# A change to a kernel

A Trainium2 kernel in raw Bass. Each change is traced through the code before it is run; then its result is given, and at the end why.

## The inputs

From the reference program:

~~~python
D_MODEL = 1024
BATCH = 1
SEQ = 1024
DEPTH = 2
N_A_LAYERS = DEPTH // 2
N_B_LAYERS = DEPTH - N_A_LAYERS
CONV_WIDTH = 31
N_HEADS = 8
HEAD_DIM = D_MODEL // N_HEADS // 2
V_DIM = 2 * HEAD_DIM
QK_WIDTH = N_HEADS * 2 * HEAD_DIM
V_WIDTH = N_HEADS * V_DIM
D_FF = -(-(8 * D_MODEL) // (3 * 256)) * 256
Q_BLOCK = 128
EPS = 1e-6
kernel_name = "yoco_conformer_diffattn_alibi"
_drawn_inputs = setup_inputs
def setup_inputs(seed: int = 0) -> dict:
    key = jax.random.key(seed)
    ks = iter(jax.random.split(key, 32))
    f32 = jnp.float32
    def nrm(shape, scale):
        return jax.random.normal(next(ks), shape, f32) * scale
    def gain(shape):
        return 1.0 + nrm(shape, 0.02)
    D = D_MODEL
    return {
        "x": nrm((BATCH, SEQ, D), 1.0),
        "conv_norm_g": gain((N_A_LAYERS, D)),
        "pw1_w": nrm((N_A_LAYERS, D, 2 * D), D ** -0.5),
        "pw1_b": nrm((N_A_LAYERS, 2 * D), 0.02),
        "dw_w": nrm((N_A_LAYERS, CONV_WIDTH, D), CONV_WIDTH ** -0.5),
        "dw_b": nrm((N_A_LAYERS, D), 0.02),
        "conv_ln_g": gain((N_A_LAYERS, D)),
        "conv_ln_b": nrm((N_A_LAYERS, D), 0.02),
        "pw2_w": nrm((N_A_LAYERS, D, D), D ** -0.5),
        "pw2_b": nrm((N_A_LAYERS, D), 0.02),
        "kv_norm_g": gain((D,)),
        "w_k": nrm((D, QK_WIDTH), D ** -0.5),
        "w_v": nrm((D, V_WIDTH), D ** -0.5),
        "attn_norm_g": gain((N_B_LAYERS, D)),
        "w_q": nrm((N_B_LAYERS, D, QK_WIDTH), D ** -0.5),
        "lambda_q1": nrm((N_B_LAYERS, HEAD_DIM), 0.1),
        "lambda_k1": nrm((N_B_LAYERS, HEAD_DIM), 0.1),
        "lambda_q2": nrm((N_B_LAYERS, HEAD_DIM), 0.1),
        "lambda_k2": nrm((N_B_LAYERS, HEAD_DIM), 0.1),
        "subln_g": gain((N_B_LAYERS, V_DIM)),
        "w_o": nrm((N_B_LAYERS, V_WIDTH, D), V_WIDTH ** -0.5),
        "ffn_norm_g": gain((DEPTH, D)),
        "ffn_w1": nrm((DEPTH, D, D_FF), D ** -0.5),
        "ffn_w3": nrm((DEPTH, D, D_FF), D ** -0.5),
        "ffn_w2": nrm((DEPTH, D_FF, D), D_FF ** -0.5),
        "final_norm_g": gain((D,)),
    }
def setup_inputs(seed=0):
    import zlib
    import numpy as np
    out = dict(_drawn_inputs(seed))
    spreads = {}
    factors = {'conv_norm_g': 3.462,
     'pw1_b': 2.898,
     'conv_ln_g': 2.968,
     'conv_ln_b': 3.198,
     'kv_norm_g': 4.477,
     'attn_norm_g': 6.401,
     'lambda_k2': 4.003,
     'subln_g': 6.205,
     'ffn_norm_g': 2.88,
     'final_norm_g': 2.812}
    for name, (base, spread) in spreads.items():
        noise = np.random.default_rng([zlib.crc32(name.encode()), seed]).standard_normal(out[name].shape)
        drawn = base * np.exp(spread * noise) if base else spread * noise
        out[name] = __import__('jax').numpy.asarray(drawn.astype(out[name].dtype))
    for name, factor in factors.items():
        out[name] = (out[name] * factor).astype(out[name].dtype)
    return out
~~~

## The kernel

This version passes the check below. Parts that the changes do not touch are left out, as marked.

~~~python
import math
from contextlib import ExitStack
import concourse.bass as bass
from concourse import mybir
F32 = mybir.dt.float32
F32R = mybir.dt.float32r
F16 = mybir.dt.float16
ALU = mybir.AluOpType
ACT = mybir.ActivationFunctionType
AX_X = mybir.AxisListType.X
P = 128
D = 1024
T = 1024
HT = 512
KC = D // P
TB = T // P
# ... lines 17 to 20 left out
HEADS = 8
# ... lines 22 to 29 left out
RING = 4
# ... lines 31 to 49 left out
KB = 1024
X_AT = 0
S_AT = 32 * KB
G_AT = S_AT + 64 * KB
RAW_AT = G_AT + 48 * KB
W_AT = RAW_AT + 8 * KB
# ... lines 56 to 58 left out
def trunk(nc, a, out):
    with ExitStack() as ctx:
# ... lines 61 to 79 left out
        ATh = at("ATh", [P, TB, 2 * P], F32R, G_AT)
# ... lines 81 to 89 left out
        raw = [at(f"raw{r}", [P, KC, P], F32, RAW_AT + r * 4 * KB) for r in range(2)]
        Wh = [at(f"Wh{r}", [P, KC, P], F32R, W_AT + r * 8 * KB) for r in range(RING)]
        Wl = [at(f"Wl{r}", [P, KC, P], F32R, W_AT + r * 8 * KB + 4 * KB) for r in range(RING)]
# ... lines 93 to 98 left out
        ob, rb = vS[:, 0:HT], vS[:, HT:T]
# ... lines 100 to 119 left out
        ps = nc.alloc_psum_tensor("ps", [P, 8, HT], F32)
# ... lines 121 to 124 left out
        x_in = [sem(f"x_in{t}") for t in range(TB)]
# ... lines 126 to 131 left out
        raw_in = [sem(f"raw_in{r}") for r in range(2)]
        raw_ok = sem("raw_ok")
        w_hi = sem("w_hi")
        w_lo = sem("w_lo")
# ... lines 136 to 164 left out
        bias_ok = sem("bias_ok")
        pj_mm = sem("pj_mm")
        pj_ev = sem("pj_ev")
        qk_hi = sem("qk_hi")
        qk_lo = sem("qk_lo")
# ... lines 170 to 174 left out
        tr_mm = sem("tr_mm")
        tr_hi = sem("tr_hi")
# ... lines 177 to 180 left out
        ostd_ok = sem("ostd_ok")
        orec_ok = sem("orec_ok")
        o_ev = sem("o_ev")
        o_hi = sem("o_hi")
        o_lo = sem("o_lo")
        wo_mm = sem("wo_mm")
# ... lines 187 to 195 left out
        def flat(ap):
            return ap.rearrange("p a b -> p (a b)")
        def n_block(turn, s):
            return turn * RING + s + 1
        def n_half(turn, s, hf, off=0):
            return turn * (2 * RING) + (2 * s + hf + 1 - 2 * off)
# ... lines 202 to 217 stand in the diff
            for n, (name, (at0, rows)) in enumerate(VECS.items()):
                src = a[name]
                flat_src = src.rearrange("a (r p) -> (a r) p", p=P) if len(src.shape) == 2 else \
                    src.rearrange("(r p) -> r p", p=P)
                sp.dma_start(vrow[at0:at0 + rows, :], flat_src).then_inc(vec_in, 16)
            sp.dma_start(dwrow[:, :, :], a["dw_w"][0].rearrange("j (c p) -> (j c) p", p=P)
                         .rearrange("(s q) p -> q s p", s=2)).then_inc(vec_in, 16)
            for n, name in enumerate(("lambda_q1", "lambda_k1", "lambda_q2", "lambda_k2")):
                sp.dma_start(lamv[:, n, :], a[name].broadcast_to([P, HD])).then_inc(vec_in, 16)
            xin = a["x"][0].rearrange("(t p) d -> t p d", p=P)
            for t in range(2):
                sp.dma_start(xrow[:, t, :], xin[t]).then_inc(x_in[t], 16)
            def load(turn, s, src, first=False):
                if not first:
                    sp.wait_ge(w_lo, turn * RING + (s - 1))
                sp.dma_start(raw[s % 2][:, 0:src.shape[1], :] if len(src.shape) == 3 else flat(raw[s % 2]),
                             src).then_inc(raw_in[s % 2], 16)
            pw1 = a["pw1_w"][0].rearrange("(k p) n -> p k n", p=P)
            pw2 = a["pw2_w"][0].rearrange("(k p) n -> p k n", p=P)
            def pw1_turn(i, first=False):
                for s in range(RING):
                    c0 = (2 * i + s // 2) * P + (s % 2) * D
                    load(TURN_PW1 + i, s, pw1[:, :, bass.ds(c0, P)], first and s < 2)
                    if first and s == 1:
                        for t in range(2, TB):
                            sp.dma_start(xrow[:, t, :], xin[t]).then_inc(x_in[t], 16)
# ... lines 244 to 246 left out
            with sp.Fori(0, KC // RING) as i:
                for s in range(RING):
                    load(TURN_PW2 + i, s, pw2[:, :, bass.ds((RING * i + s) * P, P)])
            def ffn(layer, turn0):
# ... lines 251 to 253 left out
                def group(g, size, turn):
                    with sp.Fori(0, size // 2) as i:
                        for s in range(RING):
                            c0 = (g * GROUP + 2 * i + s // 2) * P
                            load(turn + i, s, (u3 if s % 2 else u1)[:, :, bass.ds(c0, P)])
                    with sp.Fori(0, KC // RING) as i:
                        for s in range(RING):
                            load(turn + size // 2 + i, s,
                                 u2[:, bass.ds(g * GROUP, size), bass.ds((RING * i + s) * P, P)])
                with sp.Fori(0, GROUPS) as g:
                    group(g, GROUP, turn0 + g * GROUP_TURNS)
                group(GROUPS, REST, turn0 + GROUPS * GROUP_TURNS)
            ffn(0, TURN_FFN0)
            wq = a["w_q"][0].rearrange("(k p) n -> p k n", p=P)
# ... lines 268 to 289 stand in the diff
                sp.dma_start(out[0, t * P:(t + 1) * P, :], yout[:, t, :]).then_inc(stored, 16)
            sp.wait_ge(stored, 16 * TB)
        @block.gpsimd
        def _(pool):
            pool.memset(ident[:, :], 0.0).then_inc(consts, 1)
# ... lines 295 to 299 left out
            def passed(turn, s, gain=None):
                pool.wait_ge(raw_in[s % 2], turn * 32 + 16 * (s // 2 + 1))
                if gain is None:
                    pool.sem_inc(raw_ok, 1)
                else:
                    at0 = VECS[gain][0]
                    g = vec[:, at0:at0 + KC].unsqueeze(2).to_broadcast([P, KC, P])
                    r = raw[s % 2][:, :, :]
# ... lines 308 to 333 left out
            with pool.Fori(0, KC // 2 - 1) as i:
# ... lines 335 to 348 left out
            passed(TURN_FFN0, 0)
            passed(TURN_FFN0, 1)
            sum_squares(2)
            passed(TURN_FFN0, 2)
# ... lines 353 to 369 stand in the diff
                      allow_small_or_imprecise_dtypes=True).then_inc(bias_ok, 1)
            pool.wait_ge(bias_ok, 1)
            pool.tensor_scalar(bt, sc1[:, :], Q_SHIFT / QK_SCALE, 0.0, ALU.mult, ALU.add).then_inc(bias_ok, 1)
            def head_bias(h):
                pool.wait_ge(s_ev, h * (2 * TB) + 2)
                apart(pool)
                pool.wait_ge(bias_ok, 2 * h + 2)
                apart(pool)
                pool.tensor_scalar(bt, bt, 0.5, 0.0, ALU.mult, ALU.add).then_inc(bias_ok, 1)
                pool.wait_ge(bias_ok, 2 * h + 3)
# ... lines 380 to 399 stand in the diff
            sum_squares(4)
            passed(TURN_FFN1, 2)
            passed(TURN_FFN1, 3)
            pass_turns(TURN_FFN1 + 1, FFN_TURNS - 1)
            sum_squares(5)
        @block.scalar
        def _(act):
            def squares(n, k, src):
                act.wait_ge(acc_ok, k + ((KC + 1) * n + 1))
                apart(act)
                act.activation(sq[:, :], src, ACT.Square).then_inc(sq_ok, 1)
            def root(n):
                for hf in range(2):
                    act.wait_ge(var_mm, 2 * n + hf + 1)
                    act.activation(rstd[:, hf * HT:(hf + 1) * HT], ps[:, var_bank[n] + hf, :], ACT.Sqrt, bias=eps,
                                   scale=1.0 / D).then_inc(std_ok, 1)
            def renorm(n, x_base, hi_base, gain, gain_at=0):
                with act.Fori(0, KC) as k:
                    if x_base is not None:
                        act.wait_ge(x_ok, k + (x_base + 1))
                        apart(act)
                    act.activation(Sh[:, k, :], xT[:, k, :], ACT.Copy,
                                   scale=1.0 if gain is None else col(gain, gain_at + k)).then_inc(s_hi, 1)
                    squares(n, k, xT[:, k, :])
                root(n)
            for t in range(TB):
                act.wait_ge(xt_mm, t + 1)
                act.activation(xT[:, :, t * P:(t + 1) * P],
                               ps[:, 2 * (t % 4):2 * (t % 4) + 2, :].rearrange("p b (c q) -> p (b c) q", q=P),
                               ACT.Copy).then_inc(xt_ev, 1)
# ... lines 430 to 433 left out
            act.activation(flat(Wh[0]), flat(raw[0]), ACT.Copy).then_inc(w_hi, 1)
            act.wait_ge(raw_ok, 2)
            act.activation(flat(Wh[1]), flat(raw[1]), ACT.Copy).then_inc(w_hi, 1)
            act.wait_ge(vec_ev, 3)
            act.wait_ge(xt_ev, TB)
            renorm(0, None, 0, "conv_norm_g")
            def pw1_pair(turn, n, cc, next_turn, first=False):
                for s in (0, 1):
                    b = 2 * cc + s + 2
                    if first and b < RING:
                        act.wait_ge(raw_ok, b + 1)
                        act.activation(flat(Wh[b]), flat(raw[b % 2]), ACT.Copy).then_inc(w_hi, 1)
# ... lines 446 to 453 left out
                for j in range(ACT_TAPS):
# ... lines 455 to 464 left out
                    act.activation(dst[:, :], up[:, cc, j:j + T], ACT.Copy,
                                   scale=dw[:, bass.ds(j * KC + n, 1)]).then_inc(prod_ok, 1)
            def w_split(turn, s, off=0):
# ... lines 468 to 470 left out
                act.activation(flat(Wh[s2]), flat(raw[s2 % 2]), ACT.Copy).then_inc(w_hi, 1)
# ... lines 472 to 476 left out
            for hf in range(2):
                act.wait_ge(mean_mm, hf + 1)
                act.activation(mu[:, hf * HT:(hf + 1) * HT], ps[:, hf, :], ACT.Copy, scale=1.0 / D).then_inc(mu_ok, 1)
# ... lines 480 to 483 left out
            with act.Fori(0, KC) as k:
# ... lines 485 to 490 left out
                act.activation(Sh[:, k, :], cv[:, k, :], ACT.Copy).then_inc(s_hi, 1)
# ... lines 492 to 496 left out
            def ffn(layer, turn0):
                off = HEADS * RING * layer
                def group(g, size, turn):
                    with act.Fori(0, size // 2) as i:
                        for cc in range(2):
# ... lines 502 to 507 left out
                            for hf in range(2):
                                act.wait_ge(hid_t, m + (hf + 1))
                                apart(act)
                                act.activation(Gh[:, 2 * i + cc, hf * HT:(hf + 1) * HT], tmp[:, hf, 1, :],
                                               ACT.Copy).then_inc(hid_hi, 1)
# ... lines 513 to 518 left out
                    else:
                        with act.Fori(0, KC // RING) as i:
                            down(i, RING)
                with act.Fori(0, GROUPS) as g:
                    group(g, GROUP, turn0 + g * GROUP_TURNS)
# ... lines 524 to 533 stand in the diff
                    act.wait_ge(s_mm, h * (2 * TB))
                act.activation(Qh[:, :], qS[:, :], ACT.Copy).then_inc(qk_hi, 1)
                act.activation(Kh[:, :], kS[:, :], ACT.Copy).then_inc(qk_hi, 1)
            def exps(h, i, c):
                w = (i + 1) * P
                act.wait_ge(s_ev, h * (2 * TB) + (2 * i + c + 3))
                v = (sc1[:, 0:w] if c else sc0[:, i % 2, 0:w])
                m = 2 * (i % 2) + c
                act.activation(v, v, ACT.Exp, bias=negmax[:, m:m + 1], scale=-1.0,
                               accum_out=rowsum[:, m:m + 1]).then_inc(e_ok, 1)
# ... lines 544 to 556 stand in the diff
            def out_root(h, hf):
                act.wait_ge(ov_mm, h * 2 + (hf + 1))
                act.activation(rb, ps[:, 1, :], ACT.Sqrt, bias=eps, scale=1.0 / P).then_inc(ostd_ok, 1)
            def out_hi(h, hf):
                act.wait_ge(o_ev, h * 2 + (hf + 2))
# ... lines 562 to 606 stand in the diff
            for s in range(2):
                b = TURN_FFN1 * RING + s
                act.wait_ge(raw_ok, b + 1)
                act.activation(flat(Wh[s]), flat(raw[s]), ACT.Copy).then_inc(w_hi, 1)
            act.wait_ge(wo_ev, HEADS * 16 + 1)
            renorm(4, None, 4 * KC, "ffn_norm_g", KC)
            ffn(1, TURN_FFN1)
            with act.Fori(0, KC) as k:
# ... lines 615 to 617 left out
            for t in range(TB):
                act.wait_ge(yt_mm, t + 1)
                act.activation(yout[:, t, :], flat(ps[:, 2 * (t % 4):2 * (t % 4) + 2, :]),
                               ACT.Copy).then_inc(yt_ev, 1)
        @block.vector
        def _(dve):
# ... lines 624 to 627 left out
            def w_lo_of(turn, s):
                t2, s2 = turn + (s + 2) // RING, (s + 2) % RING
                dve.wait_ge(w_hi, n_block(t2, s2))
                dve.tensor_tensor(flat(Wl[s2]), flat(raw[s2 % 2]), flat(Wh[s2]).bitcast(F32),
                                  ALU.subtract).then_inc(w_lo, 1)
            def recip(n):
                for hf in range(2):
                    v = rstd[:, hf * HT:(hf + 1) * HT]
                    dve.wait_ge(std_ok, 2 * n + hf + 1)
                    dve.reciprocal(v, v).then_inc(rstd_ok, 1)
# ... lines 638 to 646 left out
            dve.tensor_copy(vec[:, :], ps[:, 6, 0:NVEC]).then_inc(vec_ev, 1)
            dve.tensor_copy(dw[:, 0:DWR], ps[:, 7, 0:DWR]).then_inc(vec_ev, 1)
            dve.tensor_copy(dw[:, DWR:2 * DWR], ps[:, 7, P:P + DWR]).then_inc(vec_ev, 1)
# ... lines 650 to 659 left out
            for b in range(2):
                dve.wait_ge(w_hi, b + 1)
                dve.tensor_tensor(flat(Wl[b]), flat(raw[b]), flat(Wh[b]).bitcast(F32), ALU.subtract).then_inc(w_lo, 1)
# ... lines 663 to 665 left out
            def pw1_pair(turn, n, cc):
# ... lines 667 to 669 left out
                for hf in range(2):
                    dve.wait_ge(mm, n_half(turn, 2 * cc + 1, hf))
                    r = rstd[:, hf * HT:(hf + 1) * HT]
                    dve.tensor_tensor(tmp[:, hf, 0, :], ps[:, gate + hf, :], r, ALU.mult).then_inc(gate_t, 1)
                    dve.tensor_tensor(tmp[:, hf, 1, :], ps[:, val + hf, :], r, ALU.mult).then_inc(val_t, 1)
# ... lines 675 to 682 left out
                for m in range(DVE_TAPS):
                    j = ACT_TAPS + m
                    wj = dw[:, bass.ds(j * KC + n, 1)]
                    src = up[:, cc, j:j + T]
                    if m == 0:
                        dve.tensor_scalar(o, src, wj, col("dw_b", n), ALU.mult, ALU.add).then_inc(conv_s, 1)
                    else:
                        dve.wait_ge(conv_s, n * DVE_TAPS + m)
                        dve.scalar_tensor_tensor(o, src, wj, o, ALU.mult, ALU.add).then_inc(conv_s, 1)
# ... lines 692 to 720 left out
            def ffn(layer, turn0, x_base):
                off = HEADS * RING * layer
                def group(g, size, turn, last):
# ... lines 724 to 751 left out
                    def down(i, splits):
                        for s in range(RING):
# ... lines 754 to 756 left out
                            for hf in range(2):
                                xs = xT[:, n, hf * HT:(hf + 1) * HT]
                                dve.wait_ge(mm, n_half(turn + size // 2 + i, s, hf, off))
                                ins = dve.tensor_tensor(xs, ps[:, 2 * s + hf, :], xs, ALU.add)
                                if hf:
                                    ins.then_inc(x_ok if last else rel, 1)
                            if last:
                                dve.wait_ge(x_ok, n + (x_base + 1))
                                dve.sem_inc(rel, 1)
                    if layer == 1 and last:
                        for i in range(KC // RING):
                            down(i, RING if i + 1 < KC // RING else RING - 2)
                    else:
                        with dve.Fori(0, KC // RING) as i:
                            down(i, RING)
                with dve.Fori(0, GROUPS) as g:
                    group(g, GROUP, turn0 + g * GROUP_TURNS, False)
                group(GROUPS, REST, turn0 + GROUPS * GROUP_TURNS, True)
# ... lines 775 to 787 stand in the diff
                else:
                    dve.tensor_tensor((kS, vS)[m // 2 - 1][:, cs], ps[:, 0, :], rstd[:, cs],
                                      ALU.mult).then_inc(pj_ev, 1)
            def qk_low(h):
                for n, (lo, hi, st) in enumerate(((Ql, Qh, qS), (Kl, Kh, kS))):
                    dve.wait_ge(qk_hi, h * 2 + (n + 1))
                    dve.tensor_tensor(lo[:, :], st[:, :], hi[:, :].bitcast(F32), ALU.subtract).then_inc(qk_lo, 1)
            def score_rows(h, i, c):
                w = (i + 1) * P
                b0 = (TB - 1 - i) * P
                dve.wait_ge(s_mm, h * (2 * TB) + (2 * i + c + 1))
                if c and i:
                    dve.wait_ge(a_ok, h * TB + i)
                apart(dve)
                m = 2 * (i % 2) + c
                dve.tensor_tensor_reduce(sc1[:, 0:w] if c else sc0[:, i % 2, 0:w],
                                         flat(ps[:, 2 + 2 * c:4 + 2 * c, :])[:, 0:w], bias[:, b0:b0 + w],
                                         -QK_SCALE / Q_SHIFT, 3e38, ALU.add, ALU.min, negmax[:, m:m + 1]).then_inc(s_ev, 1)
            def att_weights(h, i):
                w = (i + 1) * P
                p0 = sc0[:, i % 2, 0:w]
                m = 2 * (i % 2)
                dve.wait_ge(e_ok, h * (2 * TB) + (2 * i + 2))
                dve.reciprocal(rrow, rowsum[:, m:m + 2]).then_inc(att_s, 1)
                dve.wait_ge(att_s, h * ATT_STEPS + (3 * i + 1))
                dve.tensor_tensor(rlam, rrow[:, 1:2], neg_lam, ALU.mult).then_inc(att_s, 1)
                dve.wait_ge(att_s, h * ATT_STEPS + (3 * i + 2))
                dve.tensor_scalar(sc1[:, 0:w], sc1[:, 0:w], rlam, None, ALU.mult).then_inc(att_s, 1)
                dve.wait_ge(att_s, h * ATT_STEPS + (3 * i + 3))
                dve.scalar_tensor_tensor(p0, p0, rrow[:, 0:1], sc1[:, 0:w], ALU.mult, ALU.add).then_inc(a_ok, 1)
            def v_low(h, n):
                dve.wait_ge(tr_hi, h * TR + (n + 1))
                dve.tensor_tensor(flat(Vl[:, 4 * n:4 * n + 4, :]), ps[:, 6, :],
                                  flat(Vh[:, 4 * n:4 * n + 4, :]).bitcast(F32), ALU.subtract).then_inc(tr_ev, 1)
            def weights_low(h, i, n):
                j0 = 4 * n
                nj = min(4, i + 1 - j0)
                qs = slice((i % 2) * P, (i % 2 + 1) * P)
# ... lines 826 to 835 stand in the diff
                dve.wait_ge(o_hi, h * 2 + (hf + 1))
                dve.scalar_tensor_tensor(Ol[:, cs], ob, sub_g, Oh[:, cs].bitcast(F32),
                                         ALU.mult, ALU.subtract).then_inc(o_lo, 1)
            def add_out(h, m, bank):
                hf, n = m // KC, m % KC
                xs = xT[:, n, hf * HT:(hf + 1) * HT]
# ... lines 842 to 899 stand in the diff
                b = TURN_FFN1 * RING + s
                dve.wait_ge(w_hi, b + 1)
                dve.tensor_tensor(flat(Wl[s]), flat(raw[s]), flat(Wh[s]).bitcast(F32), ALU.subtract).then_inc(w_lo, 1)
            for m in range(KC, 2 * KC):
                add_out(HEADS - 1, m, 2 + m % 4)
# ... lines 905 to 907 left out
            for hf in range(2):
                cs = slice(hf * HT, (hf + 1) * HT)
# ... lines 910 to 913 left out
        def _(pe):
            def transpose(dst, src, m=P):
                return pe.transpose(dst, src, ident[0:m, 0:m])
            pe.wait_ge(consts, 4)
            pe.wait_ge(vec_in, 16 * (len(VECS) + 5))
            transpose(ps[:, 6, 0:NVEC], vrow[0:NVEC, :], NVEC).then_inc(vec_t, 1)
            for s in range(2):
                transpose(ps[:, 7, s * P:s * P + DWR], dwrow[:, s, :], DWR).then_inc(vec_t, 1)
# ... lines 922 to 935 left out
            def dense(turn, s, src_h, src_l, chunks, rel_off=0, ready=None, bank=None):
                pe.wait_ge(w_lo, n_block(turn, s))
# ... lines 938 to 958 left out
            pe.wait_ge(xt_ev, TB)
# ... lines 960 to 1013 left out
            def project(h, m, k0, k1, ready=None):
                slot = (0, 1, 0)[m // 2]
                cs = slice(m % 2 * HT, (m % 2 + 1) * HT)
                for k in range(k0, k1):
                    if ready is not None:
                        pe.wait_ge(s_lo, ready + k + 1)
                    ins = product(ps[:, 0, :], Wh[slot][:, k, :], Wl[slot][:, k, :], Sh[:, k, cs], Sl[:, k, cs],
                                  k == 0, k == KC - 1)
                if k1 == KC:
                    ins.then_inc(pj_mm, 1)
            def scores(h, i, c):
                qs = slice(i * P, (i + 1) * P)
                cp = slice(c * HD, (c + 1) * HD)
                pe.wait_ge(s_ev, h * (2 * TB) + (2 * i + c + 1))
                for n0 in range(0, (i + 1) * P, HT):
                    n1 = min((i + 1) * P, n0 + HT)
                    ins = product(ps[:, 2 + 2 * c + n0 // HT, 0:n1 - n0], Qh[cp, qs], Ql[cp, qs],
                                  Kh[cp, n0:n1], Kl[cp, n0:n1], True, True)
                ins.then_inc(s_mm, 1)
            def v_turn(h, n):
                pe.wait_ge(pj_ev, h * 6 + (5 + n + 1))
                pe.wait_ge(tr_ev, h * TR + (n + 1))
                for j in range(4):
                    ins = transpose(ps[:, 6, j * P:(j + 1) * P], vS[:, (4 * n + j) * P:(4 * n + j + 1) * P])
                ins.then_inc(tr_mm, 1)
            def weights_turn(h, i, n):
                pe.wait_ge(a_ok, h * TB + (i + 1))
                pe.wait_ge(tr_ev, h * TR + (TR_AT[i] + n + 1))
                for j in range(4 * n, min(4 * n + 4, i + 1)):
                    ins = transpose(ps[:, 6, (j - 4 * n) * P:(j - 4 * n + 1) * P], sc0[:, i % 2, j * P:(j + 1) * P])
                ins.then_inc(tr_mm, 1)
            def values(h, pair):
                i = 2 * pair + 1
                q0 = pair % 2 * 2 * P
                pe.wait_ge(tr_ev, h * TR + (TR_AT[i] + i // 4 + 2))
                if pair % 2 == 0:
                    pe.wait_ge(o_ev, h * 2 + (pair // 2 + 1))
                for j in range(i + 1):
                    c0 = P if j == i else 0
                    ins = product(ps[:, 7, q0 + c0:q0 + 2 * P], Vh[:, j, :], Vl[:, j, :],
                                  ATh[:, j, c0:2 * P], ATl[:, j, c0:2 * P], j == 0, j == i)
                ins.then_inc(pv_mm, 1)
            def out_sum(h, hf, before):
                pe.wait_ge(osq_ok, h * 2 + (hf + 1))
                pe.wait_ge(wo_ev, before)
                pe.matmul(ps[:, 1, :], ones[:, :], ob, start=True, stop=True).then_inc(ov_mm, 1)
            def unit(h, m, bank=1):
                hf, n = m // KC, m % KC
                cs = slice(hf * HT, (hf + 1) * HT)
                if m % KC == 0:
                    pe.wait_ge(o_lo, h * 2 + (hf + 1))
                pe.wait_ge(wo_ev, h * 16 + (m + 1 if bank == 1 else m - 2))
# ... lines 1066 to 1126 stand in the diff
            ffn(1, TURN_FFN1, 4, 4 * KC, HEADS * RING)
            pe.wait_ge(rel, (TURNS - HEADS) * RING + RING)
            variance(5)
            for t in range(TB):
                pe.wait_ge(y_ok, KC * (t // 4 + 1))
# ... lines 1132 to 1135 left out
                for k in range(KC):
                    ins = transpose(ps[:, 2 * (t % 4) + k // 4, (k % 4) * P:(k % 4 + 1) * P],
# ... lines 1138 to 1140 left out
_INS = ["x", "conv_norm_g", "pw1_w", "pw1_b", "dw_w", "dw_b", "conv_ln_g", "conv_ln_b", "pw2_w", "pw2_b", "kv_norm_g",
        "w_k", "w_v", "attn_norm_g", "w_q", "lambda_q1", "lambda_k1", "lambda_q2", "lambda_k2", "subln_g", "w_o",
# ... lines 1143 to 1158 left out
~~~

## The check

Each version is built for the chip and then run in the instruction-level simulator with its race detector on. The run must end, and the outputs must be finite and agree with the reference within bounds. A version can fail by a data race, a semaphore race, a deadlock, NaN or inf, wrong values, a read of memory that it has not written, or a refusal by the build. The simulator fills memory that was never written with NaN and refuses most reads of bytes that still belong to an earlier tile.

## Change 1, to the kernel above

~~~diff
--- before.py
+++ after.py
@@ -202,16 +202,34 @@
         def n_rel(turn, s):
             return turn * RING + s + 1
         ATT0 = TURN_ATT * RING
-        O_R, Q_R, K_R, V_R = range(4)
+        Q_R, K_R, V_R, O_R = range(4)
+        SLOT = {Q_R: 0, K_R: 1, V_R: 0, O_R: 3}
         def att_block(h, r):
-            return h * 4 + (ATT0 + 2 + r)
+            return h * 4 + (ATT0 + 3 + r)
+        def att_stage(r):
+            return (ATT0 + 3 + r) % 2
         def att_landed(h, r):
-            return h * 32 + 16 * ((ATT0 + 2 + r) // 2 + 1)
+            return h * 32 + 16 * ((ATT0 + 3 + r) // 2 + 1)
         TR = 14
         TR_AT = [2 + sum(1 + j // 4 for j in range(i)) for i in range(TB)]
         def groups(i):
             return range(0, i + 1, 4)
-        WO_STEPS = [[], [0, 1, 2, 3]] + [[4 + 2 * i, 5 + 2 * i] for i in range(TB - 2)]
+        BESIDE = [("w", "w", "w", ""), ("ppp", "ppw", "pppw", ""), ("ppp", "pp", "pwppw", ""),
+                  ("ppw", "ppp", "wppp", ""), ("ppw", "pp", "wpp", "pp"), ("pp", "ppw", "pp", "w"),
+                  ("pp", "p", "p", "p"), ("pp", "", "wwp", "ppw")]
+        EARLY = BESIDE[TB - 1][2].count("w") + BESIDE[TB - 1][3].count("w")
+        def beside(i, part, on_p, on_w):
+            done = "".join("".join(b) for b in BESIDE[:i]) + "".join(BESIDE[i][:part])
+            p, w = done.count("p"), done.count("w") + EARLY
+            for c in BESIDE[i][part]:
+                if c == "p":
+                    on_p(p // KC, p % KC)
+                    p += 1
+                else:
+                    on_w(-1 if w < 2 * KC else 0, w % (2 * KC))
+                    w += 1
+        def units_before(i, part=0):
+            return EARLY + ("".join("".join(b) for b in BESIDE[:i]) + "".join(BESIDE[i][:part])).count("w")
         w1, w3, w2 = a["ffn_w1"], a["ffn_w3"], a["ffn_w2"]
         @block.sync
         def _(sp):
@@ -268,22 +286,21 @@
             wk = a["w_k"].rearrange("(k p) n -> p k n", p=P)
             wv = a["w_v"].rearrange("(k p) n -> p k n", p=P)
             def att_load(h, r, src):
+                st = raw[att_stage(r)]
                 sp.wait_ge(w_lo, att_block(h, r) - 1)
-                st = raw[(ATT0 + r) % 2]
-                sp.dma_start(st[:, :, :] if len(src.shape) == 3 else flat(st), src).then_inc(raw_in[(ATT0 + r) % 2], 16)
+                sp.dma_start(st[:, :, :] if len(src.shape) == 3 else flat(st), src).then_inc(raw_in[att_stage(r)], 16)
             def qkv_cols(w, h):
                 return w[:, :, bass.ds(h * P, P)]
             wo = a["w_o"][0]
             for b, w in enumerate((wq, wk, wv)):
-                att_load(0, b - 2, qkv_cols(w, 0))
-            for r, w in ((Q_R, wq), (K_R, wk), (V_R, wv)):
-                att_load(0, r, qkv_cols(w, 1))
-            with sp.Fori(1, HEADS - 1) as h:
-                att_load(h, O_R, wo[bass.ds((h - 1) * P, P), :])
+                att_load(0, b - 3, qkv_cols(w, 0))
+            def head_blocks(h):
                 for r, w in ((Q_R, wq), (K_R, wk), (V_R, wv)):
                     att_load(h, r, qkv_cols(w, h + 1))
-            att_load(HEADS - 1, 0, wo[(HEADS - 2) * P:(HEADS - 1) * P, :])
-            att_load(HEADS - 1, 1, wo[(HEADS - 1) * P:HEADS * P, :])
+                att_load(h, O_R, wo[bass.ds(h * P, P), :])
+            with sp.Fori(0, HEADS - 1) as h:
+                head_blocks(h)
+            att_load(HEADS - 1, 0, wo[(HEADS - 1) * P:HEADS * P, :])
             ffn(1, TURN_FFN1)
             for t in range(TB):
                 sp.wait_ge(yt_ev, t + 1)
@@ -353,17 +370,17 @@
             passed(TURN_FFN0, 3)
             pass_turns(TURN_FFN0 + 1, FFN_TURNS - 1)
             def att_passed(h, r, gain=None):
-                pool.wait_ge(raw_in[(ATT0 + r) % 2], att_landed(h, r))
+                pool.wait_ge(raw_in[att_stage(r)], att_landed(h, r))
                 if gain is None:
                     pool.sem_inc(raw_ok, 1)
                 else:
                     at0 = VECS[gain][0]
                     g = vec[:, at0:at0 + KC].unsqueeze(2).to_broadcast([P, KC, P])
-                    rw = raw[(ATT0 + r) % 2][:, :, :]
+                    rw = raw[att_stage(r)][:, :, :]
                     pool.tensor_tensor(rw, rw, g, ALU.mult).then_inc(raw_ok, 1)
                     pool.wait_ge(raw_ok, att_block(h, r) + 1)
-            att_passed(0, -2, "attn_norm_g")
-            att_passed(0, -1, "kv_norm_g")
+            att_passed(0, -3, "attn_norm_g")
+            att_passed(0, -2, "kv_norm_g")
             sum_squares(3)
             bt = bias[:, :]
             pool.iota(sc1[:, :], pattern=[[1, T]], base=-(T - P), channel_multiplier=-1,
@@ -380,20 +397,22 @@
                 apart(pool)
                 pool.affine_select(out=bias[:, T - P:T], in_=bias[:, T - P:T], compare_op=ALU.is_ge, fill=MASKED,
                                    base=0, pattern=[[-1, P]], channel_multiplier=1).then_inc(bias_ok, 1)
-            head_bias(0)
-            att_passed(0, 0, "kv_norm_g")
-            att_passed(0, Q_R, "attn_norm_g")
-            att_passed(0, K_R, "kv_norm_g")
-            att_passed(0, V_R, "kv_norm_g")
-            with pool.Fori(1, HEADS - 1) as h:
-                att_passed(h, O_R)
+            att_passed(0, -1, "kv_norm_g")
+            def head_pool(h):
                 att_passed(h, Q_R, "attn_norm_g")
                 head_bias(h)
                 att_passed(h, K_R, "kv_norm_g")
                 att_passed(h, V_R, "kv_norm_g")
+                att_passed(h, O_R)
+            head_bias(0)
+            att_passed(0, Q_R, "attn_norm_g")
+            att_passed(0, K_R, "kv_norm_g")
+            att_passed(0, V_R, "kv_norm_g")
+            att_passed(0, O_R)
+            with pool.Fori(1, HEADS - 1) as h:
+                head_pool(h)
+            head_bias(HEADS - 1)
             att_passed(HEADS - 1, 0)
-            head_bias(HEADS - 1)
-            att_passed(HEADS - 1, 1)
             passed(TURN_FFN1, 0)
             passed(TURN_FFN1, 1)
             pool.wait_ge(wo_ev, HEADS * 16 + 1)
@@ -524,10 +543,11 @@
                 group(GROUPS, REST, turn0 + GROUPS * GROUP_TURNS)
             ffn(0, TURN_FFN0)
             renorm(3, KC, 3 * KC, None)
-            def att_split(h, r, slot, used_sem, used):
+            def att_split(h, r, used_sem, used, slot=None):
                 act.wait_ge(raw_ok, att_block(h, r) + 1)
                 act.wait_ge(used_sem, used)
-                act.activation(flat(Wh[slot]), flat(raw[(ATT0 + r) % 2]), ACT.Copy).then_inc(w_hi, 1)
+                act.activation(flat(Wh[SLOT[r] if slot is None else slot]), flat(raw[att_stage(r)]),
+                               ACT.Copy).then_inc(w_hi, 1)
             def split_qk(h):
                 act.wait_ge(pj_ev, h * 6 + 5)
                 if not isinstance(h, int) or h > 0:
@@ -544,13 +564,12 @@
             def v_split(h, n):
                 act.wait_ge(tr_mm, h * TR + (n + 1))
                 act.activation(flat(Vh[:, 4 * n:4 * n + 4, :]), ps[:, 6, :], ACT.Copy).then_inc(tr_hi, 1)
-            def weights_split(h, i):
-                for n, j0 in enumerate(groups(i)):
-                    nj = min(4, i + 1 - j0)
-                    act.wait_ge(tr_mm, h * TR + (TR_AT[i] + n + 1))
-                    act.activation(ATh[:, j0:j0 + nj, (i % 2) * P:(i % 2 + 1) * P],
-                                   ps[:, 6, 0:nj * P].rearrange("p (j q) -> p j q", q=P),
-                                   ACT.Copy).then_inc(tr_hi, 1)
+            def weights_split(h, i, n):
+                j0 = 4 * n
+                nj = min(4, i + 1 - j0)
+                act.wait_ge(tr_mm, h * TR + (TR_AT[i] + n + 1))
+                act.activation(ATh[:, j0:j0 + nj, (i % 2) * P:(i % 2 + 1) * P],
+                               ps[:, 6, 0:nj * P].rearrange("p (j q) -> p j q", q=P), ACT.Copy).then_inc(tr_hi, 1)
             def out_square(h, hf):
                 act.wait_ge(pv_mm, h * 4 + (2 * hf + 2))
                 act.activation(ob, ps[:, 7, :], ACT.Square).then_inc(osq_ok, 1)
@@ -562,45 +581,56 @@
                 act.activation(Oh[:, hf * HT:(hf + 1) * HT], ob, ACT.Copy, scale=sub_g).then_inc(o_hi, 1)
             def head(h, first=False, last=False):
                 for i in range(TB):
-                    if i == 0:
-                        v_split(h, 0)
-                        exps(h, 0, 0)
-                        exps(h, 0, 1)
-                        v_split(h, 1)
-                        if not first:
-                            att_split(h, O_R, 3, tr_mm, h * TR)
-                            out_square(h - 1, 1)
-                        if not last:
-                            att_split(h, Q_R, 0, pj_mm, h * 6 + 6)
+                    more = i + 1 < TB
                     if i == 1 and not first:
                         out_root(h - 1, 1)
                     if i == 5:
                         out_root(h, 0)
-                    if i + 1 < TB:
+                    if i == TB - 1 and not last:
+                        split_qk(h + 1)
+                    if more:
                         exps(h, i + 1, 0)
+                    if i == 0:
+                        v_split(h, 0)
+                        if not first:
+                            out_square(h - 1, 1)
+                        if not last:
+                            att_split(h, Q_R, pj_mm, h * 6 + 6)
+                        exps(h, 1, 1)
+                        v_split(h, 1)
+                    weights_split(h, i, 0)
+                    if more and i:
                         exps(h, i + 1, 1)
-                    if i == 2 and not last:
-                        att_split(h, K_R, 1, pj_mm, h * 6 + 4)
-                    if i == 4 and not last:
-                        att_split(h, V_R, 0, pj_mm, h * 6 + 8)
-                    weights_split(h, i)
                     if i == 1 and not first:
                         out_hi(h - 1, 1)
+                    if i == 2 and not last:
+                        att_split(h, K_R, pj_mm, h * 6 + 4)
+                    if i == 3 and not last:
+                        att_split(h, V_R, pj_mm, h * 6 + 8)
+                    if i >= 4:
+                        weights_split(h, i, 1)
                     if i == 4:
                         out_square(h, 0)
                     if i == 5:
                         out_hi(h, 0)
+                    if i == 6:
+                        if first:
+                            att_split(h, O_R, pj_mm, 1)
+                        else:
+                            att_split(h, 0 if last else O_R, wo_mm, h * 16, 3)
                 if not last:
-                    split_qk(h + 1)
+                    exps(h + 1, 0, 0)
+                    exps(h + 1, 0, 1)
             act.wait_ge(raw_ok, ATT0 + 3)
             act.wait_ge(pj_mm, 2)
             act.activation(flat(Wh[0]), flat(raw[0]), ACT.Copy).then_inc(w_hi, 1)
             split_qk(0)
+            exps(0, 0, 0)
+            exps(0, 0, 1)
             head(0, first=True)
             with act.Fori(1, HEADS - 1) as h:
                 head(h)
             head(HEADS - 1, last=True)
-            att_split(HEADS - 1, 1, 3, tr_mm, HEADS * TR)
             out_square(HEADS - 1, 1)
             out_root(HEADS - 1, 1)
             out_hi(HEADS - 1, 1)
@@ -775,13 +805,16 @@
             ffn(0, TURN_FFN0, KC)
             renorm(3, 3 * KC, None)
             ATT_STEPS = 3 * TB
-            def att_lo(slot, b, r):
-                dve.wait_ge(w_hi, b + 1)
-                dve.tensor_tensor(flat(Wl[slot]), flat(raw[(ATT0 + r) % 2]), flat(Wh[slot]).bitcast(F32),
+            def att_lo(h, r, slot=None):
+                sl = SLOT[r] if slot is None else slot
+                dve.wait_ge(w_hi, att_block(h, r) + 1)
+                dve.tensor_tensor(flat(Wl[sl]), flat(raw[att_stage(r)]), flat(Wh[sl]).bitcast(F32),
                                   ALU.subtract).then_inc(w_lo, 1)
             def projected(h, m):
                 cs = slice(m % 2 * HT, (m % 2 + 1) * HT)
                 dve.wait_ge(pj_mm, h * 6 + (m + 1))
+                if m == 4 and not (isinstance(h, int) and h == 0):
+                    dve.wait_ge(o_lo, h * 2 - 1)
                 if m < 2:
                     dve.scalar_tensor_tensor(qS[:, cs], ps[:, 0, :], Q_SHIFT, rstd[:, cs],
                                              ALU.mult, ALU.mult).then_inc(pj_ev, 1)
@@ -826,10 +859,12 @@
                 dve.wait_ge(tr_hi, h * TR + (TR_AT[i] + n + 1))
                 dve.tensor_tensor(ATl[:, j0:j0 + nj, qs], ps[:, 6, 0:nj * P].rearrange("p (j q) -> p j q", q=P),
                                   ATh[:, j0:j0 + nj, qs].bitcast(F32), ALU.subtract).then_inc(tr_ev, 1)
+            def out_recip(h, hf, part):
+                v = rb[:, part * (HT // 2):(part + 1) * (HT // 2)]
+                dve.wait_ge(ostd_ok, h * 2 + (hf + 1))
+                dve.reciprocal(v, v).then_inc(orec_ok, 1)
             def out_norm(h, hf):
-                dve.wait_ge(ostd_ok, h * 2 + (hf + 1))
-                dve.reciprocal(rb, rb).then_inc(orec_ok, 1)
-                dve.wait_ge(orec_ok, h * 2 + (hf + 1))
+                dve.wait_ge(orec_ok, h * 4 + (2 * hf + 2))
                 dve.tensor_tensor(ob, ps[:, 7, :], rb, ALU.mult).then_inc(o_ev, 1)
             def out_low(h, hf):
                 cs = slice(hf * HT, (hf + 1) * HT)
@@ -842,58 +877,76 @@
                 dve.wait_ge(wo_mm, h * 16 + (m + 1))
                 dve.tensor_tensor(xs, ps[:, bank, :], xs, ALU.add).then_inc(wo_ev, 1)
             def head(h, first=False, last=False):
+                def on_p(m, k):
+                    if k == KC - 1 and not last:
+                        projected(h + 1, m)
+                def on_w(dh, m):
+                    if dh == 0:
+                        add_out(h, m, 1)
+                    elif not first:
+                        add_out(h - 1, m, 1)
                 for i in range(TB):
+                    more = i + 1 < TB
+                    if more:
+                        score_rows(h, i + 1, 0)
+                    att_weights(h, i)
+                    if i == TB - 1 and not last:
+                        qk_low(h + 1)
+                    if i == 2 and not first:
+                        out_low(h - 1, 1)
+                    if i == 6:
+                        out_low(h, 0)
+                    beside(i, 0, on_p, on_w)
                     if i == 0:
                         v_low(h, 0)
-                        dve.wait_ge(bias_ok, 2 * h + 4)
-                        score_rows(h, 0, 0)
-                        score_rows(h, 0, 1)
+                    if more:
+                        score_rows(h, i + 1, 1)
+                    if i == 0:
                         v_low(h, 1)
-                        if not first:
-                            att_lo(3, att_block(h, O_R), O_R)
-                        if not last:
-                            att_lo(0, att_block(h, Q_R), Q_R)
-                    units = [] if first else WO_STEPS[i]
-                    for m in units[:1]:
-                        add_out(h - 1, m, 1)
-                    if i + 1 < TB:
-                        score_rows(h, i + 1, 0)
-                    att_weights(h, i)
-                    if i + 1 < TB:
-                        score_rows(h, i + 1, 1)
+                    beside(i, 1, on_p, on_w)
+                    if i == 1 and not first:
+                        out_recip(h - 1, 1, 0)
+                    if i == 5:
+                        out_recip(h, 0, 0)
                     weights_low(h, i, 0)
                     if i == 1 and not first:
+                        out_recip(h - 1, 1, 1)
                         out_norm(h - 1, 1)
                     if i == 5:
+                        out_recip(h, 0, 1)
                         out_norm(h, 0)
-                    if i >= 2 and not last:
-                        projected(h + 1, i - 2)
-                    for m in units[1:]:
-                        add_out(h - 1, m, 1)
+                    if i == 0 and not last:
+                        att_lo(h, Q_R)
+                    beside(i, 2, on_p, on_w)
+                    if i == 2 and not last:
+                        att_lo(h, K_R)
+                    if i == 3 and not last:
+                        att_lo(h, V_R)
                     if i >= 4:
                         weights_low(h, i, 1)
-                    if i == 1 and not first:
-                        out_low(h - 1, 1)
-                    if i == 5:
-                        out_low(h, 0)
-                    if i == 2 and not last:
-                        att_lo(1, att_block(h, K_R), K_R)
-                    if i == 4 and not last:
-                        att_lo(0, att_block(h, V_R), V_R)
+                    if i == 6:
+                        att_lo(h, 0 if last else O_R, 3)
+                    beside(i, 3, on_p, on_w)
                 if not last:
-                    qk_low(h + 1)
+                    dve.wait_ge(bias_ok, 2 * h + 6)
+                    score_rows(h + 1, 0, 0)
+                    score_rows(h + 1, 0, 1)
             for m in range(6):
                 projected(0, m)
                 if m == 1:
-                    att_lo(0, ATT0 + 2, 0)
+                    att_lo(0, -1, 0)
             qk_low(0)
+            dve.wait_ge(bias_ok, 4)
+            score_rows(0, 0, 0)
+            score_rows(0, 0, 1)
             head(0, first=True)
             with dve.Fori(1, HEADS - 1) as h:
                 head(h)
             head(HEADS - 1, last=True)
-            att_lo(3, att_block(HEADS - 1, 1), 1)
-            for m in range(KC):
+            for m in range(EARLY, KC):
                 add_out(HEADS - 1, m, 2 + m % 4)
+            out_recip(HEADS - 1, 1, 0)
+            out_recip(HEADS - 1, 1, 1)
             out_norm(HEADS - 1, 1)
             out_low(HEADS - 1, 1)
             for s in range(2):
@@ -1066,61 +1119,69 @@
                 product(ps[:, bank, :], Wh[3][:, n, :], Wl[3][:, n, :], Oh[:, cs], Ol[:, cs], True, True) \
                     .then_inc(wo_mm, 1)
             def head(h, first=False, last=False):
+                def on_p(m, k):
+                    if last:
+                        return
+                    if k == 0:
+                        if m % 2 == 0:
+                            pe.wait_ge(w_lo, att_block(h, Q_R + m // 2) + 1)
+                        pe.wait_ge(pj_ev, h * 6 + (6 + m + 1))
+                    project(h + 1, m, k, k + 1)
+                def on_w(dh, m):
+                    if dh == 0:
+                        if m == 0:
+                            pe.wait_ge(w_lo, att_block(h, 0 if last else O_R) + 1)
+                        unit(h, m)
+                    elif not first:
+                        unit(h - 1, m)
                 for i in range(TB):
-                    units = [] if first else WO_STEPS[i]
-                    proj = i >= 2 and not last
+                    if i == 1 and not first:
+                        out_sum(h - 1, 1, h * 16 - 15 + units_before(1))
+                        pe.wait_ge(ostd_ok, h * 2)
+                    if i == 5:
+                        out_sum(h, 0, 1 if first else h * 16 - 15 + units_before(5))
+                    if i + 1 < TB:
+                        scores(h, i + 1, 0)
+                    beside(i, 0, on_p, on_w)
+                    if i == 5:
+                        pe.wait_ge(ostd_ok, h * 2 + 1)
                     if i == 0:
                         if not first:
                             values(h - 1, 3)
                         v_turn(h, 0)
-                        pe.wait_ge(qk_lo, h * 2 + 2)
-                        scores(h, 0, 0)
-                        scores(h, 0, 1)
+                    if i + 1 < TB:
+                        scores(h, i + 1, 1)
+                    if i == 0:
                         v_turn(h, 1)
-                    if i == 1 and not first:
-                        out_sum(h - 1, 1, h * 16 - 15)
-                        pe.wait_ge(w_lo, att_block(h, O_R) + 1)
-                        pe.wait_ge(ostd_ok, h * 2)
-                    if i == 5:
-                        out_sum(h, 0, 1 if first else h * 16 - 15 + WO_STEPS[5][0])
-                    if proj:
-                        if i % 2 == 0:
-                            pe.wait_ge(w_lo, att_block(h, Q_R + (i - 2) // 2) + 1)
-                        pe.wait_ge(pj_ev, h * 6 + (6 + i - 2 + 1))
-                        project(h + 1, i - 2, 0, 4)
-                    if i == 5 and not first:
-                        pe.wait_ge(ostd_ok, h * 2 + 1)
-                    for m in units[:1]:
-                        unit(h - 1, m)
                     if i % 2 == 0 and i:
                         values(h, i // 2 - 1)
-                    if i + 1 < TB:
-                        scores(h, i + 1, 0)
-                        scores(h, i + 1, 1)
-                    if proj:
-                        project(h + 1, i - 2, 4, 6)
+                    beside(i, 1, on_p, on_w)
                     weights_turn(h, i, 0)
-                    if proj:
-                        project(h + 1, i - 2, 6, 8)
-                    for m in units[1:]:
-                        unit(h - 1, m)
+                    beside(i, 2, on_p, on_w)
                     if i >= 4:
                         weights_turn(h, i, 1)
+                    beside(i, 3, on_p, on_w)
+                if not last:
+                    first_scores(h + 1)
+            def first_scores(h):
+                pe.wait_ge(qk_lo, h * 2 + 2)
+                scores(h, 0, 0)
+                scores(h, 0, 1)
             for m in range(6):
                 if m % 2 == 0:
                     pe.wait_ge(w_lo, ATT0 + m // 2 + 1)
                 pe.wait_ge(pj_ev, m + 1)
                 project(0, m, 0, KC, 3 * KC if m == 0 else None)
+            first_scores(0)
             head(0, first=True)
             with pe.Fori(1, HEADS - 1) as h:
                 head(h)
             head(HEADS - 1, last=True)
             values(HEADS - 1, 3)
-            pe.wait_ge(w_lo, att_block(HEADS - 1, 1) + 1)
             pe.wait_ge(s_ev, HEADS * 2 * TB + 2)
-            for m in range(KC):
+            for m in range(EARLY, KC):
                 unit(HEADS - 1, m, 2 + m % 4)
-            out_sum(HEADS - 1, 1, HEADS * 16 - 15)
+            out_sum(HEADS - 1, 1, HEADS * 16 - 15 + EARLY)
             for m in range(KC, 2 * KC):
                 unit(HEADS - 1, m, 2 + m % 4)
             pe.wait_ge(wo_ev, HEADS * 16 + 1)
~~~

### Trace

1. The hunks in order.
 - Helpers: regions renumber to Q 0, K 1, V 2, O 3. `att_block` becomes `h * 4 + (ATT0 + 3 + r)`, and `SLOT` and `att_stage` are new. `BESIDE` places projections (p) and output units (w).
 - sync: loads now go Q, K, V, O per head; head 7 loads one block.
 - gpsimd: passes blocks in that order; `att_passed(0,-1)` moves before `head_bias(0)`.
 - scalar: `att_split` signature, per-group `weights_split`, `split_qk(h + 1)` at row 7, next head's first `exps` at head end.
 - vector: `att_lo` signature, an `o_lo` wait in `projected`, a halved reciprocal (`orec_ok` twice per half), units and projections through `beside`.
 - tensor: the same schedule, `first_scores`, tail units from `EARLY`.

2. `BESIDE` counts. The p per row are 0, 8, 8, 8, 8, 6, 5, 5 = 48 = 6·KC. The w per row are 3, 2, 2, 2, 2, 2, 0, 3 = 16. `EARLY` = 2+1 = 3. Row 0 gives units 3, 4, 5 of h-1; row 1 gives 6, 7; row 2 gives 8, 9; row 3 gives 10, 11; row 4 gives 12, 13; row 5 gives 14, 15. Row 7 reaches w = 16, so units 0, 1, 2 of h. Every unit appears once, and tensor and vector walk the same strings.

3. Blocks. The first three are r = -3..-1, ATT0+0..2. Head 0 has 3..6, head 6 has 27..30, and `att_load(HEADS - 1, 0, ...)` is 31: 32 in all, which `off = HEADS * RING * layer` expects. Stages (ATT0 a multiple of 4): Q raw[1], K raw[0], V raw[1], O raw[0], last O raw[1]. `att_landed` is 16·(b//2+1), the count on that stage. A load of b waits `w_lo` >= b-1, so b-2 has been consumed. sync, gpsimd, scalar and vector all go in block order.

4. Are weight slots overwritten early?
 - Q(h+1) goes to Wh[0] after `pj_mm` h·6+6, the end of V(h).
 - K goes to Wh[1] after h·6+4.
 - V goes to Wh[0] after h·6+8, the end of Q(h+1), finished in row 2; the split is in row 3.
 - O(h) goes to Wh[3] after `wo_mm` h·16, reached in row 5; the split is in row 6.
 - In head 0 the wait is `pj_mm` 1, after every FFN0 matmul in tensor order.
 - Tensor waits `w_lo` at m = 0, 2, 4 and at unit 0. The removed O wait has thus moved with its first use.

5. Could the gpsimd order stall the new head-end wait `dve.wait_ge(bias_ok, 2 * h + 6)`? That needs `head_bias(h+1)`, behind `att_passed(h+1, Q_R)`. Block 4h+7 loads once V(h), block 4h+5, is consumed in vector row 3; O(h) before it needs K(h), row 2. `head_bias(h+1)` waits `s_ev` (h+1)·16+2, set by `score_rows(h,7,1)` in row 6. All precede the wait. For h = 6, `head_bias(HEADS - 1)` follows the loop directly.

6. Scores run ahead now. `scores(h,i,c)` waits `s_ev` h·16+2i+c+1, the evacuation of (i-1,c). `score_rows(i,0)` overwrites sc0[i%2], last read by `weights_turn(i-2)`. That sits in tensor row i-2, ahead of scores(i,0) in row i-1, and matmuls complete in program order. For sc1, rows above 0 wait `a_ok`. Row 0 of the next head skips that wait, but its `s_mm` follows `weights_turn(h,7)`, which waited `a_ok` h·8+8.

7. Is `split_qk(h+1)` at row 7 too early? It waits `pj_ev` (h+1)·6+5, where `projected(h+1,3)` lands (row 4), and `s_mm` (h+1)·16, after scores(h,7,1) in row 6. Qh and Kh are free. `qk_low` follows `qk_hi`, so Ql and Kl are free too, and `first_scores` waits `qk_lo`.

8. The alias `ob, rb = vS[:, 0:HT], vS[:, HT:T]` is sharpest. Projection m = 4 has six p in row 5 and ends in row 6 part 0. There `projected(h+1,4)` writes ob, last read by `out_low(h,0)`, issued just before in row 6. The new wait `o_lo >= h * 2 - 1` becomes 2h+1 for argument h+1: exactly that `out_low`, which itself follows `out_hi`. m = 5 writes rb in row 7 part 3, past `out_norm(h,0)`. In the next head `out_square(h-1,1)` writes ob after `v_split(h,0)`, whose `tr_mm` proves `v_turn(h,0)` has read it. `out_root` writes rb in row 1, after `v_split(h,1)`. Covered on each side.

9. Bank 1 is shared by units and the `out_sum` product. Row 1: before = (h-1)·16+1+6, so units through 5 are evacuated, then `ostd_ok` h·2 holds back unit 6. Row 5: `units_before(5)` = 14, units through 13. The p in between use bank 0, and the `ostd_ok` h·2+1 wait precedes unit 14. That wait is now unconditional, so head 0's unit 0 is safe too. Unit 0 in row 7 waits `wo_ev` h·16+1 and `o_lo` h·2+1.

10. `orec_ok` rises by two per half: (0,0) ends at 2, (h-1,1) at 4h, (7,1) at 32. `out_norm` waits h·4+2·hf+2, the same numbers. Each half is reciprocated in place, a legal SBUF operand, after `ostd_ok`.

11. Row 0 as a deadlock test.
 - Tensor: scores(1,0), unit 3, values(h-1,3), v_turn(0), scores(1,1), v_turn(1), unit 4, weights_turn, unit 5.
 - Scalar: exps(1,0), v_split(0), out_square, Q split, exps(1,1), v_split(1), weights_split.
 - Vector: score_rows(1,0), att_weights(0), add 3, v_low(0), score_rows(1,1), v_low(1), add 4, weights_low, att_lo, add 5.
 
 Each wait points to an earlier item. Row 1: tensor halts on `ostd_ok` until `out_root(h-1,1)`, first in scalar's row 1, behind only weights_split(h,0,0). Row 2's `out_low(h-1,1)` needs `out_hi`, which ends scalar row 1. Row 7: units 0 and 1 come between the two weights_turns, and the adds stand in the same place on vector. No cycle appears.

12. Transposed weights: `values(h,0)` precedes weights_turn(2,0), whose `tr_mm` releases the ATh rewrite. `values(h-1,3)` precedes v_turn(h,0), so Vh is safe. Bank 7 refills for pair 2 in row 6 after `o_ev` h·2+2, from row 5.

13. Tail: units 3..7 use banks 5, 2, 3, 4, 5. Tensor first waits `s_ev` 130, the final count 7·16+15+3. Unit 7 waits `wo_ev` h·16+5, so unit 3 has left bank 5. `out_sum` waits 116 = 7·16+1+3. Block 31 is split and waited on in head 7, so the removed tail wait has no use left. FFN1's loads into raw[0] and raw[1] wait for blocks 30 and 31.

14. First-head paths: `projected(0,4)` skips the `o_lo` wait by the integer test, while h+1 = 1 waits for 1, which `out_low(0,0)` supplies. `first_scores` is defined before `head(0)` is called. The left-out lines hold buffer addresses and semaphore starting increments; the Trainium skill does not say more of them.

15. Weighing: no count disagreed and no cycle was found. The riskiest new access is `projected(h+1,4)` over ob, closed by `dve.wait_ge(o_lo, h * 2 - 1)`. Residual doubt lies in register use by the extra loop expressions and in unseen aliases. The forecast is a pass.

Verdict before the run: it passes the check (chance of passing: 88 in 100).

### Result

The version passed the check.

## Why change 1 passed

A near version failed with a data race:

~~~text
RaceCondition: Single-core race (core 0)
WRITE(Vh_69) without proper synchronization with prior op READ(Vh_69) which is PE instruction #4883, but this WRITE is only synchronized with PE instructions through #4871.
Prior Instruction I-8699 :  PE Matmult out=[dt.float32@ps_set+3840:[[4096, 128], [1, 256]]] in=[dt.float32r@ATh_63_set:[[2048, 128], [1, 256]], dt.float32r@Vh_69_set:[[1024, 128], [1, 128]]] start_tensor_calc=False stop_tensor_calc=False tile_size=(128, 128) tile_position=(0, 0) 
[cut]
~~~

From that version to this one (the hunks that bear on the fault; 5 others are left out):

~~~diff
--- before.py
+++ after.py
@@ -1136,6 +1136,4 @@
                         unit(h - 1, m)
                 for i in range(TB):
-                    if i == 0:
-                        v_turn(h, 0)
                     if i == 1 and not first:
                         out_sum(h - 1, 1, h * 16 - 15 + units_before(1))
@@ -1148,9 +1146,11 @@
                     if i == 5:
                         pe.wait_ge(ostd_ok, h * 2 + 1)
+                    if i == 0:
+                        if not first:
+                            values(h - 1, 3)
+                        v_turn(h, 0)
                     if i + 1 < TB:
                         scores(h, i + 1, 1)
                     if i == 0:
-                        if not first:
-                            values(h - 1, 3)
                         v_turn(h, 1)
                     if i % 2 == 0 and i:
~~~

The easiest place to break is the head boundary, where `Vh` passes from head h-1 to head h. The last reader is `values(h - 1, 3)`. The first new writer is `v_split(h, 0)`, which waits only for `act.wait_ge(tr_mm, h * TR + (n + 1))`. That semaphore is raised by the last transpose of `v_turn(h, 0)`.

In the passing tensor stream `values(h - 1, 3)` stands directly before `v_turn(h, 0)`. Matmuls complete in program order (TensorE skill page), so the increment also proves those reads done.

The near version issued `v_turn(h, 0)` at the top of row 0 and `values(h - 1, 3)` only after `scores(h, i + 1, 1)`, so the same wait proved nothing about the reads. The message fits: a write of `Vh_69` is synchronized through PE #4871, while the read is #4883. That read's output offset 3840 is bank 7 (3584) plus 256, the columns of pair 1 or 3. The pair is likely `values(h - 1, 3)` against `v_split(h, 0)`; the part of the message shown does not print the writer. `v_split(h, 1)` was covered, because `v_turn(h, 1)` followed the reads.

The rule comes from the code's semaphore chain, the skill page's completion order and the message. On a chip the same overwrite could corrupt the product (not run).

The trace in hindsight. The forecast was right. Step 12 decided it: "`values(h-1,3)` precedes v_turn(h,0), so Vh is safe" names exactly the order that the near version lacked, though in one line, while step 15 ranked the `ob` alias as the riskiest access.

The recounts hold: 48 p and 16 w, `EARLY` 3, blocks 3..6 to 31, `bias_ok` 2h+6, `orec_ok` 32, `s_ev` 130, `wo_ev` 116.

Step 14 left buffer addresses and starting increments open; the run settles both for the simulator, as well as the doubt in step 15 over registers and aliases.

To carry over. When a schedule change moves the last reader of a buffer past a signal on TensorE, check that a wait releasing the next writer still rests on an increment of that reader, or of a matmul, transpose or drain issued after it, here `values(h - 1, 3)` before `v_turn(h, 0)`.
